# A change to a kernel

A Trainium2 kernel in Tile. Each change is traced through the code before it is run; then its result is given, and at the end why.

## The inputs

From the reference program:

~~~python
D_MODEL = 1024
BATCH = 1
SEQ = 1024
DEPTH = 1
GLA_HEADS = 4
GLA_DK = 64
GLA_DV = 128
GLA_RANK = 16
GLA_GATE_TEMP = 16.0
GLA_CHUNK = 64
GLA_WIDTH = GLA_HEADS * GLA_DV
DIFF_HEADS = 4
DIFF_DH = 64
DIFF_DV = 2 * DIFF_DH
DIFF_WIDTH = DIFF_HEADS * DIFF_DV
Q_BLOCK = 128
MIX_WIDTH = GLA_WIDTH + DIFF_WIDTH
REL_BUCKETS = 32
REL_MAX_DIST = 128
D_FF = 2816
CONV_WIDTH = 3
N_MOD = 6
EPS = 1e-6
IN_SIZES = (
    GLA_HEADS * GLA_DK,
    GLA_HEADS * GLA_DK,
    GLA_WIDTH,
    GLA_WIDTH,
    GLA_RANK,
    GLA_RANK,
    DIFF_HEADS * 2 * DIFF_DH,
    DIFF_HEADS * 2 * DIFF_DH,
    DIFF_WIDTH,
)
IN_TOTAL = sum(IN_SIZES)
kernel_name = "hymba_gla_diffattn_convffn_encoder"
_first_inputs = setup_inputs
_narrow_inputs = setup_inputs
~~~

The reference program's inputs, by name, type and shape:

~~~text
x: float32 [1, 1024, 1024]
c: float32 [1, 1024]
positions: int32 [1, 1024]
w_ada: float32 [1, 1024, 6144]
b_ada: float32 [1, 6144]
attn_norm_w: float32 [1, 1024]
w_in: float32 [1, 1024, 3104]
gla_dec_w_fwd: float32 [1, 16, 256]
gla_dec_b_fwd: float32 [1, 256]
gla_dec_w_bwd: float32 [1, 16, 256]
gla_dec_b_bwd: float32 [1, 256]
gla_norm_w: float32 [1, 512]
diff_lambda_q1: float32 [1, 64]
diff_lambda_k1: float32 [1, 64]
diff_lambda_q2: float32 [1, 64]
diff_lambda_k2: float32 [1, 64]
diff_norm_w: float32 [1, 128]
rel_bias_table: float32 [32, 4]
w_out: float32 [1, 1024, 1024]
ffn_norm_w: float32 [1, 1024]
w_up: float32 [1, 1024, 5632]
conv_w: float32 [1, 3, 5632]
conv_b: float32 [1, 5632]
w_down: float32 [1, 2816, 1024]
final_norm_w: float32 [1024]
~~~

## The kernel

This version passes the check below. Parts that the changes do not touch are left out, as marked.

~~~python
from contextlib import ExitStack
import concourse.bass as bass
import concourse.tile as tile
from concourse import mybir
from concourse.masks import make_identity
from concourse._compat import with_exitstack
F32 = mybir.dt.float32
F32R = mybir.dt.float32r
I32 = mybir.dt.int32
AF = mybir.ActivationFunctionType
ALU = mybir.AluOpType
AX = mybir.AxisListType
PSUM = bass.MemoryType.PSUM
P = 128
L = 1024
D = 1024
KT = D // P
NTT = L // P
TH = 512
GH = 4
DK = 64
DV = 128
DIFF_DV = 128
RANK = 16
CH = 64
NCH = L // CH
DH_HEADS = 4
BUCKETS = 32
DFF = 2816
NFT = DFF // P
EPS = 1e-6
LAM_INIT = 0.2
INV_SQRT = 0.125
TEMP = 16.0
OFF_QG, OFF_KG, OFF_VG, OFF_RG = 0, 256, 512, 1024
OFF_LRF = 1536
OFF_QD, OFF_KD, OFF_VD = 1568, 2080, 2592
NREL = 2 * L - 1
PITCH = 2 * L
FAST_HEAD = P * (PITCH + 1) + PITCH
GEN0 = DH_HEADS * FAST_HEAD
GEN_BLK = P * PITCH
SK_SIZE = GEN0 + DH_HEADS * NTT * GEN_BLK
STARTS = [-(1 << 24), -90, -63, -45, -31, -22, -15, -11, -7, -6, -5, -4, -3, -2, -1, 0,
          1, 2, 3, 4, 5, 6, 7, 8, 12, 16, 23, 32, 46, 64, 91]
BUCKET_AT = [15, 14, 13, 12, 11, 10, 9, 8, 7, 6, 5, 4, 3, 2, 1, 0,
             17, 18, 19, 20, 21, 22, 23, 24, 25, 26, 27, 28, 29, 30, 31]
def run_all(gen):
    for _ in gen:
        pass
class Filler:
    def __init__(self, gens):
        self.gens = list(gens)
    def step(self, n=1):
        while n > 0 and self.gens:
            try:
                next(self.gens[0])
                n -= 1
            except StopIteration:
                self.gens.pop(0)
    def drain(self):
        while self.gens:
            self.step()
@with_exitstack
def hymba_kernel(ctx, tc, ins, bounds, out):
    nc = tc.nc
    V, S, G, T = nc.vector, nc.scalar, nc.gpsimd, nc.tensor
# ... lines 68 to 70 left out
    w_out = ins["w_out"][0]
    w_up = ins["w_up"][0]
    w_down = ins["w_down"][0]
    cp = ctx.enter_context(tc.tile_pool(name="cp", bufs=1))
    sp = ctx.enter_context(tc.tile_pool(name="sp", bufs=2))
    pp = ctx.enter_context(tc.tile_pool(name="pp", bufs=1, space=PSUM))
    hp = ctx.enter_context(tc.tile_pool(name="hp", bufs=1))
    sk_t = tc.dram_tile([SK_SIZE], F32, name="sk")
    o_d = tc.dram_tile([2, 2, 2 * GH, P, TH], F32, name="o_d")
# ... lines 80 to 87 left out
    x1_d = tc.dram_tile([NTT, P, D], F32, name="x1_d")
    g_d = tc.dram_tile([NFT, P, L], F32, name="g_d")
    N_BIG, NW, N_SCR = 38, 6, {"half": 5, "sum": 4, "c1": 1}
    PAIR = [P, 2, TH]
    def big(name, dt=F32, shape=None, tag="big"):
        return hp.tile(shape or [P, L], dt, name=name, tag="big", bufs=N_BIG)
    def half(name, dt=F32, shape=None, tag="half"):
        return sp.tile(shape or [P, TH], dt, name=name, tag=tag, bufs=N_SCR[tag])
    def raw_tile(name, shape=None):
        return big(f"raw_{name}", F32, shape or [P, 4, 256])
    def w_tile(name, which, shape):
        return sp.tile(shape, F32R, name=f"w{which}_{name}", tag=f"w{which}", bufs=NW)
    def mm_ps(name, shape=None, tag="mm"):
        return pp.tile(shape or [P, TH], F32, name=name, tag=tag, bufs=2 if tag == "mm" else 1)
    def s_ps(name):
        return pp.tile([P, L], F32, name=name, tag="S", bufs=2)
    def small(name, n=1, bufs=4):
        return sp.tile([P, n], F32, name=name, tag=name.rstrip("0123456789_"), bufs=bufs)
    tsl = lambda i: slice(i * TH, (i + 1) * TH)
    psl = lambda i: slice(i * P, (i + 1) * P)
    F, B = slice(0, DK), slice(DK, P)
    ident = cp.tile([P, P], F32, name="ident")
    make_identity(nc, ident)
    ones = cp.tile([P, P], F32, name="ones")
    G.memset(ones, 1.0)
    inv_dv = cp.tile([P, P], F32, name="inv_dv")
    G.memset(inv_dv, 1.0 / DV)
    eps_c = cp.tile([P, 1], F32, name="eps_c")
    G.memset(eps_c, EPS)
    one_c = cp.tile([P, 1], F32, name="one_c")
    G.memset(one_c, 1.0)
    NPOS = 93
    pos_a = cp.tile([NPOS, 11], I32, name="pos_a")
    pos_b = cp.tile([NPOS, 11], I32, name="pos_b")
# ... lines 122 to 130 left out
    def load_x(t):
        xt[t] = big(f"x{t}")
        nc.sync.dma_start(out=xt[t], in_=x[psl(t), :])
    def load_ada(part, jj, tile_of, qs=(0, 1)):
        t = []
        for q in qs:
            w = tile_of(f"wada{part}_{jj}_{q}")
            nc.sync.dma_start(
                out=w,
                in_=w_ada[tsl(q), part * D + jj * 256: part * D + (jj + 1) * 256]
                .rearrange("(k p) n -> p k n", p=P))
            t.append(w)
        return t
# ... lines 144 to 147 left out
    for nm, src in (("a", pos_a), ("b", pos_b)):
        part_i = cp.tile([NPOS, 11], I32, name=f"part_i{nm}")
        hi_f = cp.tile([NPOS, 11], F32, name=f"hi_f{nm}")
        lo_f = cp.tile([NPOS, 11], F32, name=f"lo_f{nm}")
        V.tensor_scalar(out=part_i, in0=src, scalar1=16, scalar2=None, op0=ALU.arith_shift_right)
        V.tensor_copy(out=hi_f, in_=part_i)
        V.tensor_scalar(out=part_i, in0=src, scalar1=65535, scalar2=None, op0=ALU.bitwise_and)
        V.tensor_copy(out=lo_f, in_=part_i)
        hi_lo.append((hi_f, lo_f))
    dpos = cp.tile([NPOS, 11], F32, name="dpos")
    dlo = cp.tile([NPOS, 11], F32, name="dlo")
    V.tensor_tensor(out=dpos, in0=hi_lo[1][0], in1=hi_lo[0][0], op=ALU.subtract)
    V.tensor_tensor(out=dlo, in0=hi_lo[1][1], in1=hi_lo[0][1], op=ALU.subtract)
    V.scalar_tensor_tensor(out=dpos, in0=dpos, scalar=65536.0, in1=dlo, op0=ALU.mult, op1=ALU.add)
    V.tensor_scalar(out=dlo, in0=dpos, scalar1=1.0, scalar2=None, op0=ALU.not_equal)
    nmis = cp.tile([NPOS, 1], F32, name="nmis")
    V.tensor_reduce(out=nmis, in_=dlo, axis=AX.X, op=ALU.max)
    mis_ps = mm_ps("mis_ps")
    T.matmul(mis_ps[0:1, 0:1], nmis, ones[0:NPOS, 0:1], start=True, stop=True)
    flag_f = cp.tile([1, 1], F32, name="flag_f")
    V.tensor_scalar(out=flag_f, in0=mis_ps[0:1, 0:1], scalar1=0.5, scalar2=None, op0=ALU.is_gt)
    flag_i = cp.tile([1, 1], I32, name="flag_i")
    V.tensor_copy(out=flag_i, in_=flag_f)
# ... lines 171 to 181 left out
    cols = cp.tile([P, 64], F32, name="cols")
    cps = mm_ps("cols_ps")
    T.transpose(cps[:, 0:64], rows1, ident[0:64, 0:64])
    V.tensor_copy(out=cols, in_=cps[:, 0:64])
    attn_w, b_ada = cols[:, 8:16], cols[:, 16:64]
    silc = cp.tile([P, 8], F32, name="silc")
    S.activation(silc, cols[:, 0:8], AF.Exp, scale=-1.0)
    V.tensor_scalar(out=silc, in0=silc, scalar1=1.0, scalar2=None, op0=ALU.add)
    V.reciprocal(out=silc, in_=silc)
    V.tensor_tensor(out=silc, in0=silc, in1=cols[:, 0:8], op=ALU.mult)
    modc = cp.tile([P, 48], F32, name="modc")
    a_at = cp.tile([P, KT], F32, name="a_at")
    a_ff = cp.tile([P, KT], F32, name="a_ff")
    sh_at, sh_ff = modc[:, 0:8], modc[:, 24:32]
    def ada_acc(part, jj, tiles):
        acc = sp.tile([P, 256], F32, name=f"acc{part}_{jj}", tag="acc", bufs=2)
        for q in range(2):
            ada_half(acc, q, tiles[q])
        return acc
    def ada_half(acc, q, tile_):
        for k in range(4 * q, 4 * q + 4):
            w = tile_[:, k % 4, :]
            if k == 0:
                V.tensor_scalar(out=acc, in0=w, scalar1=silc[:, 0:1], scalar2=None, op0=ALU.mult)
            else:
                V.scalar_tensor_tensor(out=acc, in0=w, scalar=silc[:, k:k + 1], in1=acc,
                                       op0=ALU.mult, op1=ALU.add)
    def ada_cols(part, jj, tiles, acc, tag):
        ps = mm_ps(f"ada_ps{part}_{jj}", tag=tag)
        for b in range(2):
            if acc is None:
                for k in range(KT):
                    T.matmul(ps[:, b:b + 1], tiles[k // 4][:, k % 4, psl(b)], silc[:, k:k + 1],
                             start=(k == 0), stop=(k == KT - 1))
            else:
                T.matmul(ps[:, b:b + 1], acc[:, psl(b)], ones[:, 0:1], start=True, stop=True)
        c0 = part * 8 + 2 * jj
        V.tensor_tensor(out=modc[:, c0:c0 + 2], in0=ps[:, 0:2], in1=b_ada[:, c0:c0 + 2], op=ALU.add)
    def gen_ada(items):
        halves = [(part, jj, q) for part, jj in items for q in range(2)]
        load = lambda part, jj, q: load_ada(part, jj, raw_tile, (q,))[0]
# ... lines 223 to 225 left out
        for n, (part, jj, q) in enumerate(halves):
# ... lines 227 to 229 left out
            if q == 0:
                acc = sp.tile([P, 256], F32, name=f"acc{part}_{jj}", tag="acc", bufs=2)
# ... lines 232 to 236 left out
        ada_cols(*last, "mm")
    def gate_row(part, row):
        for j in range(KT):
            ps = mm_ps(f"gate_ps{part}_{j}")
            c = part * 8 + j
            T.matmul(ps[:, 0:P], modc[:, c:c + 1].to_broadcast([P, P]), ident, start=True, stop=True)
            S.copy(out=row[:, psl(j)], in_=ps[:, 0:P])
        return row
    def rstd_of(src, name, junk=None):
        if junk is None:
            junk = big(f"junk_{name}")
        ss = small(f"ss_{name}")
        S.activation(junk, src, AF.Square, accum_out=ss)
        lv = small(f"lv_{name}")
        S.activation(lv, ss, AF.Ln, scale=1.0 / D, bias=eps_c)
        rs = small(f"rs_{name}")
        S.activation(rs, lv, AF.Exp, scale=-0.5)
        return rs, junk
    def split(dst_hi, dst_lo, src, lo_eng):
        S.copy(out=dst_hi, in_=src)
        lo_eng.tensor_tensor(out=dst_lo, in0=src, in1=dst_hi.bitcast(F32), op=ALU.subtract)
    def f32_block(xn4, j, a_col, sh_col, dst, name, tag):
        ps = mm_ps(f"{name}_ps{j}", tag=tag)
        for i in range(4):
            T.transpose(ps[:, psl(i)], xn4[i][:, psl(j)], ident)
        V.tensor_scalar(out=dst, in0=ps, scalar1=a_col[:, j:j + 1], scalar2=sh_col[:, j:j + 1],
                        op0=ALU.mult, op1=ALU.add)
    def put(cb, blk, i, src, eng):
        if i % 2 == 0:
            cb[(blk, i // 2)] = [big(f"{blk}_{c}{i}", F32R, PAIR) for c in ("hi", "lo")]
        hi, lo = cb[(blk, i // 2)]
        split(hi[:, i % 2, :], lo[:, i % 2, :], src, eng)
    def sums_1(cb, i, b11, b12, eng):
        t1 = half(f"t1_{i}")
        V.tensor_tensor(out=t1, in0=b12, in1=b11, op=ALU.subtract)
        put(cb, "t1", i, t1, eng)
    def sums_2(cb, i, b11, b12, b21, b22, engs):
        V.tensor_tensor(out=b12, in0=b22, in1=b12, op=ALU.subtract)
        put(cb, "t3", i, b12, engs[0])
        V.tensor_tensor(out=b11, in0=b12, in1=b11, op=ALU.add)
        put(cb, "t2", i, b11, engs[1])
        V.tensor_tensor(out=b21, in0=b21, in1=b11, op=ALU.subtract)
        put(cb, "t4", i, b21, engs[2])
    tags = {"n": 0, "of": ("mm", "at", "mm", "o")}
    def strassen(cb, a, name, dst, done, nat=False):
        shape = [P, 2, 256] if nat else [P, TH]
        tps = range(2 if nat else 1)
        def block(src, n):
            res = []
            for c in tps:
                hi, lo = [w_tile(f"{name}{n}_{c}", x, [P, 2, 256] if nat else [P, 4, P]) for x in ("hi", "lo")]
                split(hi, lo, src[:, 2 * c:2 * c + 2, :] if nat else src, G)
                res.append((hi, lo))
            return res
        def prod(w, b, tp, n):
            tag = tags["of"][tags["n"] % len(tags["of"])]
            tags["n"] += 1
            ps = mm_ps(f"st_{name}{n}_{tp}", shape, tag)
            if not nat:
                hi, lo = w[0]
                for i in range(4):
                    bh, bl = cb[(b, i // 2)]
                    mm3(ps, hi[:, i, :], lo[:, i, :], bh[:, i % 2, :], bl[:, i % 2, :], i == 0, i == 3)
                return ps
            for e in range(2):
                for i in range(4):
                    bh, bl = cb[(b, i // 2)]
                    hi, lo = w[i // 2]
                    ts = psl(2 * tp + e)
                    mm3(ps[:, e, :], bh[:, i % 2, ts], bl[:, i % 2, ts], hi[:, i % 2, :], lo[:, i % 2, :],
                        i == 0, i == 3)
            return ps
        add = lambda o, p, q: V.tensor_tensor(out=o, in0=p, in1=q, op=ALU.add)
        sub = lambda o, p, q: V.tensor_tensor(out=o, in0=p, in1=q, op=ALU.subtract)
        def put_out(b, th, tp, p, q):
            o = dst(b, th, tp)
            add(o, p, q)
            done(b, th, tp, o)
        (a11, a12), (a21, a22) = a
        s1, s2 = [[half(f"s{i}_{name}_{tp}", F32, shape, "sum") for tp in tps] for i in range(2)]
        w = block(a11, 1)
        for tp in tps:
            S.copy(out=s1[tp], in_=prod(w, "b11", tp, 1))
            yield
        w = block(a12, 2)
        for tp in tps:
            put_out(0, 0, tp, prod(w, "b21", tp, 2), s1[tp])
            yield
        c1 = big(f"c1_{name}", F32, [P, 4, 256]) if nat else half(f"c1_{name}", F32, [P, 4, P], "c1")
        add(c1, a21, a22)
        sub(a21, a11, a21)
        sub(a11, c1, a11)
        w = block(a11, 6)
        sub(a12, a12, a11)
        for tp in tps:
            add(s1[tp], prod(w, "t2", tp, 6), s1[tp])
            yield
        w = block(a21, 7)
        for tp in tps:
            add(s2[tp], prod(w, "t3", tp, 7), s1[tp])
            yield
        w = block(c1, 5)
        for tp in tps:
            p5 = prod(w, "t1", tp, 5)
            put_out(1, 1, tp, p5, s2[tp])
            add(s1[tp], p5, s1[tp])
            yield
        w = block(a22, 4)
        for tp in tps:
            put_out(1, 0, tp, prod(w, "t4", tp, 4), s2[tp])
            yield
        w = block(a12, 3)
        for tp in tps:
            put_out(0, 1, tp, prod(w, "b22", tp, 3), s1[tp])
            yield
    def w_chunks(pieces, name, row=None):
        raw = raw_tile(name)
        for off, ap in pieces:
            nc.sync.dma_start(out=raw[:, :, off:off + ap.shape[2]], in_=ap)
        n = max(off + ap.shape[2] for off, ap in pieces)
        res = []
        for c in range(2):
            hi = w_tile(f"{name}_{c}", "hi", [P, 2, 256])
            lo = w_tile(f"{name}_{c}", "lo", [P, 2, 256])
            split(hi[:, :, 0:n], lo[:, :, 0:n], raw[:, 2 * c:2 * c + 2, 0:n], G)
            res.append((hi, lo))
        return res
    def w_rows(ap, row, name, mul_eng):
        raw = raw_tile(name, [P, 2, TH])
        nc.sync.dma_start(out=raw, in_=ap)
        res = []
        for i in range(2):
            hi = w_tile(f"{name}_{i}", "hi", [P, TH])
            lo = w_tile(f"{name}_{i}", "lo", [P, TH])
            mul_eng.tensor_tensor(out=raw[:, i, :], in0=raw[:, i, :], in1=row, op=ALU.mult)
            split(hi, lo, raw[:, i, :], G)
            res.append((hi, lo))
        return res
    def w_in_half(ranges, q, name):
        return w_chunks([(o, w_in[tsl(q), c0:c0 + n].rearrange("(k p) n -> p k n", p=P))
                         for o, c0, n in ranges], f"{name}_{q}")
    def w_in_unit(ranges, name):
        return w_in_half(ranges, 0, name) + w_in_half(ranges, 1, name)
    def wk(chunks, k):
        hi, lo = chunks[k // 2]
        return hi[:, k % 2, :], lo[:, k % 2, :]
    def mm3(ps, wh, wl, rh, rl, first, last):
        T.matmul(ps, wh, rh, start=first, stop=False)
        T.matmul(ps, wh, rl, start=False, stop=False)
        T.matmul(ps, wl, rh, start=False, stop=last)
    GQK = lambda pr: [(0, OFF_QG + pr * P, P), (P, OFF_KG + pr * P, P)]
    def xn_in_place(t):
        junk = half(f"sqx{t}").bitcast(mybir.dt.bfloat16)
        rs, _ = rstd_of(xt[t], f"xa{t}", junk)
        V.tensor_scalar(out=xt[t], in0=xt[t], scalar1=rs, scalar2=None, op0=ALU.mult)
    hb = {}
    hf = {}
    def blk(j, th):
        return f"b{j // 4 + 1}{th + 1}"
    def h_of(j, th):
        hi, lo = hb[(blk(j, th), j % 4 // 2)]
        return hi[:, j % 2, :], lo[:, j % 2, :]
    def h_blocks(jj):
# ... lines 400 to 402 left out
        V.scalar_tensor_tensor(out=a_at[:, js], in0=modc[:, 8 + 2 * jj:10 + 2 * jj], scalar=1.0,
                               in1=attn_w[:, js], op0=ALU.add, op1=ALU.mult)
        for th in range(2):
            if jj == 0 and th == 1:
                for t in range(4, NTT):
                    xn_in_place(t)
# ... lines 409 to 413 left out
        for i in (2 * jj % 4, 2 * jj % 4 + 1):
            if jj < 2:
                sums_1(hb, i, hf[(i, 0)], hf[(i, 1)], V)
            else:
                sums_2(hb, i, hf[(i, 0)], hf[(i, 1)], hf[(i + 4, 0)], hf[(i + 4, 1)], (V, G, V))
    JJ = (0, 2, 1, 3)
    def g0_blocks(jj):
        for j in (2 * jj, 2 * jj + 1):
            hi, lo = wk(g0, j)
            for th in range(2):
                for m in range(2):
                    mm3(g0_ps[m][:, tsl(th)], hi[:, psl(m)], lo[:, psl(m)], *h_of(j, th), j == 0, j == KT - 1)
    rows2 = half("rows2")[0:17, 0:P]
    lam_r = half("lam_r", F32, [P, 4, DK], "sum")[0:1]
    tabr = cp.tile([2 * BUCKETS, DH_HEADS], F32, name="tabr")
    bnd = cp.tile([2 * BUCKETS, 2], F32, name="bnd")
    def load_smalls():
        for rs_, nm in ((slice(0, 8), "ffn_norm_w"), (slice(8, 12), "gla_norm_w"), (slice(12, 13), "diff_norm_w")):
            nc.sync.dma_start(out=rows2[rs_], in_=vec(ins[nm][0]))
        for i, nm in enumerate(("gla_dec_b_fwd", "gla_dec_b_bwd")):
            nc.sync.dma_start(out=rows2[13:17, i * DK:(i + 1) * DK], in_=ins[nm][0].rearrange("(h d) -> h d", d=DK))
        for i, nm in enumerate(("diff_lambda_q1", "diff_lambda_k1", "diff_lambda_q2", "diff_lambda_k2")):
            nc.sync.dma_start(out=lam_r[:, i, :], in_=ins[nm])
        for i in range(2):
            nc.sync.dma_start(out=tabr[i * BUCKETS:(i + 1) * BUCKETS], in_=tab_in)
        nc.sync.dma_start(out=bnd, in_=bounds)
# ... lines 440 to 464 left out
    for th in range(2):
# ... lines 466 to 470 left out
    def evac_gqk(ps, pr, which, th):
        o = half(f"gqk{pr}_{which}_{th}")
        S.copy(out=o, in_=ps)
        nc.sync.dma_start(out=gqk_d[which, pr, :, tsl(th)], in_=o)
    for th in range(2):
# ... lines 476 to 479 left out
        for th in range(2):
            evac_gqk(g0_ps[m][:, tsl(th)], 0, m, th)
    cols2 = cp.tile([P, 17], F32, name="cols2")
    cps = mm_ps("cols2_ps")
    T.transpose(cps[:, 0:17], rows2, ident[0:17, 0:17])
    V.tensor_copy(out=cols2, in_=cps[:, 0:17])
# ... lines 486 to 488 left out
        V.tensor_scalar(out=tabr, in0=tabr, scalar1=-1.0, scalar2=None, op0=ALU.mult)
        S.copy(out=tabs, in_=tabr.unsqueeze(2).to_broadcast([2 * BUCKETS, DH_HEADS, P]))
        lo_sl = slice(BUCKETS, 2 * BUCKETS)
        V.tensor_tensor(out=tabs[lo_sl],
                        in0=tabr[lo_sl].unsqueeze(2).to_broadcast([BUCKETS, DH_HEADS, P]),
                        in1=tabs[lo_sl].bitcast(F32), op=ALU.subtract)
# ... lines 495 to 517 left out
    def load_bias(h, qb):
        t = big(f"bias{h}_{qb}")
        f_off = h * FAST_HEAD + (L - 1) - P * qb
        g_off = GEN0 + (h * NTT + qb) * GEN_BLK
        off = nc.s_assert_within(f_off + gen * (g_off - f_off), 0, SK_SIZE - GEN_BLK,
                                 skip_runtime_bounds_check_because="both offsets are constants of the shapes")
        src = sk_t[bass.ds(off, GEN_BLK)].rearrange("(p r) -> p r", r=PITCH)[:, 0:L]
        nc.sync.dma_start(out=t, in_=src)
        return t
    lam_p = half("lam_p", F32, [P, 2, DK], "sum")[0:1]
    V.tensor_tensor(out=lam_p, in0=lam_r[:, 0::2, :], in1=lam_r[:, 1::2, :], op=ALU.mult)
    lam_s = cp.tile([1, 2], F32, name="lam_s")
    V.tensor_reduce(out=lam_s, in_=lam_p, axis=AX.X, op=ALU.add)
    S.activation(lam_s, lam_s, AF.Exp)
    lam_v = cp.tile([1, 1], F32, name="lam_v")
    V.scalar_tensor_tensor(out=lam_v, in0=lam_s[:, 0:1], scalar=LAM_INIT, in1=lam_s[:, 1:2],
                           op0=ALU.add, op1=ALU.subtract)
    lam_ps = mm_ps("lam_ps")
    T.matmul(lam_ps[:, 0:1], ones[0:1, :], lam_v, start=True, stop=True)
    nlam = cp.tile([P, 1], F32, name="nlam")
    V.tensor_scalar(out=nlam, in0=lam_ps[:, 0:1], scalar1=-1.0, scalar2=None, op0=ALU.mult)
    dw08 = cp.tile([P, 1], F32, name="dw08")
    V.tensor_scalar(out=dw08, in0=diff_w, scalar1=1.0 - LAM_INIT, scalar2=None, op0=ALU.mult)
    def w_in_blocks(cols, name):
        a = [[None, None], [None, None]]
        for q in range(2):
            if cols[0][1] == P:
                raw = raw_tile(f"{name}_{q}")
                halves = [raw[:, :, 0:P], raw[:, :, P:2 * P]]
            else:
                halves = [raw_tile(f"{name}_{q}{b}") for b in range(2)]
            for b, (c0, n) in enumerate(cols):
                nc.sync.dma_start(out=halves[b], in_=w_in[tsl(q), c0:c0 + n].rearrange("(k p) n -> p k n", p=P))
                a[b][q] = halves[b]
        return a
    def gen_gqk(pr):
        def done(b, th, tp, o):
            nc.sync.dma_start(out=gqk_d[b, pr, :, tsl(th)], in_=o)
        a = w_in_blocks([(OFF_QG + pr * P, P), (OFF_KG + pr * P, P)], f"gqk{pr}")
        return lambda: strassen(hb, a, f"gqk{pr}", lambda b, th, tp: half(f"gqk{pr}_{b}_{th}"), done)
# ... lines 558 to 577 left out
    def gen_gr(pr):
        def done(b, th, tp, u):
            r = half(f"gr{pr}_{b}_{th}")
            S.activation(r, u, AF.Abs)
            S.activation(r, r, AF.Exp, scale=-1.0)
            S.activation(r, r, AF.Ln, bias=one_c)
            V.scalar_tensor_tensor(out=r, in0=u, scalar=0.0, in1=r, op0=ALU.min, op1=ALU.subtract)
            S.activation(r, r, AF.Exp)
            G.tensor_tensor(out=r, in0=r, in1=u, op=ALU.mult)
            nc.sync.dma_start(out=r_d[2 * pr + b, :, tsl(th)], in_=r)
        a = w_in_blocks([(OFF_RG + pr * 256, P), (OFF_RG + pr * 256 + P, P)], f"gr{pr}")
        return lambda: strassen(hb, a, f"gr{pr}", lambda b, th, tp: half(f"gr_u{pr}_{b}_{th}"), done)
    def gen_v(off, name, done):
        a = w_in_blocks([(off, 256), (off + 256, 256)], name)
        return lambda: strassen(hb, a, name, lambda b, th, tp: half(f"{name}_{b}_{th}_{tp}", F32, [P, 2, 256]), done, True)
    def gv_done(b, th, tp, o):
        t0 = 4 * th + 2 * tp
        for i in range(2):
            nc.sync.dma_start(out=v_d[2 * b + i, :, t0:t0 + 2, :], in_=o[:, :, psl(i)])
    def vd_done(b, th, tp, o):
        nc.sync.dma_start(out=vd_d[b, th, :, 2 * tp:2 * tp + 2, :], in_=o)
    vd = {}
    kd = {}
    def load_vd(pr):
        vd[pr] = [big(f"vd{pr}_{g}", shape=[P, 4, 256]) for g in range(2)]
        for g in range(2):
            nc.sync.dma_start(out=vd[pr][g], in_=vd_d[pr, g])
    def load_k(h):
        kd[h] = [big(f"k{h}_{m}", F32R) for m in range(2)]
        for m in range(2):
            nc.sync.dma_start(out=kd[h][m].bitcast(F32), in_=k_d[h, m])
# ... lines 609 to 613 left out
        rs = half(f"rsn_{name}", tag=htag)
        S.activation(rs, ms, AF.Ln, bias=eps_c)
        S.activation(rs, rs, AF.Exp, scale=-0.5)
        V.scalar_tensor_tensor(out=rs, in0=o_ps, scalar=w_col, in1=rs, op0=ALU.mult, op1=ALU.mult)
        if r_t is not None:
            G.tensor_tensor(out=rs, in0=rs, in1=r_t, op=ALU.mult)
        hi = half(f"ohi_{name}", F32R, tag=htag)
        lo = half(f"olo_{name}", F32R, tag=htag)
# ... lines 622 to 629 left out
    def att_load(h, qb):
        if qb % 2 == 0:
            q_of[(h, qb)] = q_of[(h, qb + 1)] = q = big(f"q{h}_{qb}", F32R, [P, 4, 256])
            nc.sync.dma_start(out=q.bitcast(F32), in_=q_d[h, :, :, qb * P:qb * P + 256].rearrange("m p n -> p m n"))
        b_of[(h, qb)] = load_bias(h, qb)
# ... lines 635 to 655 left out
        V.reciprocal(out=f, in_=zs[1])
        V.scalar_tensor_tensor(out=f, in0=zs[0], scalar=nlam, in1=f, op0=ALU.mult, op1=ALU.mult)
# ... lines 658 to 672 left out
        r0 = small(f"ra_{h}_{qb}")
        V.reciprocal(out=r0, in_=zs[0])
        aT_of[(h, qb)] = (aT, r0)
    def att_out(h, qb):
        th, i = qb // 4, qb % 4
# ... lines 678 to 680 left out
        aT, r0 = aT_of.pop((h, qb))
# ... lines 682 to 684 left out
        V.tensor_scalar(out=on[:, i, :], in0=o_ps, scalar1=r0, scalar2=None, op0=ALU.mult)
        if i < 3:
            return
        junk = small(f"osq_{h}_{qb}", P, 1)
# ... lines 689 to 693 left out
        ps = mm_ps(f"oT_ps{h}_{th}", [P, 4, P], "at")
        for j in range(4):
            T.transpose(ps[:, j, :], on[:, j, :], ident)
        hi = half(f"dhi{h}_{th}", F32R, [P, 4, P], "sum")
        lo = half(f"dlo{h}_{th}", F32R, [P, 4, P], "sum")
        S.activation(hi, ps, AF.Copy, scale=dw08)
        V.scalar_tensor_tensor(out=lo, in0=ps, scalar=dw08, in1=hi.bitcast(F32), op0=ALU.mult, op1=ALU.subtract)
        nc.sync.dma_start(out=o_d[th, 0, GH + h], in_=hi.bitcast(F32).rearrange("p a b -> p (a b)"))
        nc.sync.dma_start(out=o_d[th, 1, GH + h], in_=lo.bitcast(F32).rearrange("p a b -> p (a b)"))
    dc_all = cp.tile([P, GH, NCH], F32, name="dc_all")
    dc_sh = cp.tile([P, GH, NCH], F32, name="dc_sh")
# ... lines 705 to 732 left out
        V.tensor_scalar(out=la, in0=la, scalar1=0.0, scalar2=None, op0=ALU.min)
        G.tensor_tensor(out=la, in0=la, in1=ab, op=ALU.subtract)
        yield
        V.tensor_tensor_scan(out=ab[F], data0=rm[F], data1=la[F], initial=0.0, op0=ALU.mult, op1=ALU.add)
        V.tensor_tensor_scan(out=ab[B, ::-1], data0=rm[B, ::-1], data1=la[B, ::-1], initial=0.0,
                             op0=ALU.mult, op1=ALU.add)
# ... lines 739 to 741 left out
        V.tensor_copy(out=dc_all[F, h, :], in_=eqv[F, :, CH - 1])
        V.tensor_copy(out=dc_all[B, h, :], in_=eqv[B, :, 0])
        V.tensor_copy(out=dc_sh[F, h, 1:NCH], in_=dc_all[F, h, 0:NCH - 1])
        V.tensor_copy(out=dc_sh[B, h, 0:NCH - 1], in_=dc_all[B, h, 1:NCH])
# ... lines 746 to 756 left out
    def gla_mask_consts():
# ... lines 758 to 766 left out
        mf = cp.tile([P, P], I32, name="mf")
        mb = cp.tile([P, P], I32, name="mb")
        V.tensor_copy(out=mf, in_=mf_f)
        V.tensor_copy(out=mb, in_=mb_f)
        att2 = cp.tile([P, 4, P], F32, name="att2")
        G.memset(att2, 0.0)
        return mf, mb, att2
    def gla_tile(what, h, shape=None):
        return big(f"g{what}{h}", F32, shape)
    gla_of = {}
    def gen_gla_state(h):
        k2, vt, q2 = gla_tile("k", h), gla_tile("v", h, [P, NTT, P]), gla_tile("q", h)
        nc.sync.dma_start(out=k2, in_=g2_d[h, 1])
        nc.sync.dma_start(out=vt, in_=v_d[h])
        nc.sync.dma_start(out=q2, in_=g2_d[h, 0])
        dc = dc_all[:, h, :]
        st = [gla_tile(f"s{e}", h, [P, NCH // 2, P]) for e in range(2)]
        G.memset(st[0][F, 0, :], 0.0)
        G.memset(st[1][B, NCH // 2 - 1, :], 0.0)
        q3 = gla_tile("d", h)
        G.tensor_tensor(out=q3.rearrange("p (n c) -> p n c", c=CH), in0=q2.rearrange("p (n c) -> p n c", c=CH),
                        in1=dc_sh[:, h, :].unsqueeze(2).to_broadcast([P, NCH, CH]), op=ALU.mult)
        for g in range(2):
            kn = half(f"kn{h}_{g}", shape=[P, 4, P])
            kps = mm_ps(f"kn_ps{h}_{g}", [P, 4, P])
            for i in range(4):
                T.transpose(kps[:, i, :], k2[:, psl(4 * g + i)], ident)
            S.copy(out=kn, in_=kps)
            for e in range(2):
                ups = mm_ps(f"u_ps{h}_{g}_{e}", [P, 4, P])
                es = slice(e * DK, (e + 1) * DK)
                for i in range(4):
                    T.matmul(ups[:, i, :], kn[es, i, :], vt[es, 4 * g + i, :], start=True, stop=True)
                n0 = 8 * g + e
                i1 = 3 if n0 + 7 == NCH else 4
                i0 = 1 if n0 == 0 else 0
                m0 = 4 * g + e
                S.copy(out=st[1 - e][F, m0:m0 + i1, :], in_=ups[F, 0:i1, :])
                m0 = 4 * g + e - 1 + i0
                S.copy(out=st[1 - e][B, m0:4 * g + e + 3, :], in_=ups[B, i0:4, :])
            yield
        gla_of[h] = (k2, vt, q2, q3, st)
    def gen_gla_scan(h):
        st = gla_of[h][4]
        dc = dc_all[:, h, :]
        slot = lambda half_, n: st[n % 2][half_, n // 2, :]
        for n in range(1, NCH - 1):
            m = NCH - 1 - n
            for half_, a, b, d in ((F, n, n + 1, n - 1), (B, m, m - 1, m + 1)):
                V.scalar_tensor_tensor(out=slot(half_, b), in0=slot(half_, a), scalar=dc[half_, d:d + 1],
                                       in1=slot(half_, b), op0=ALU.mult, op1=ALU.add)
            if n == NCH // 2:
                yield
        yield
    def gen_gla_out(h, gmc):
        mf, mb, att2 = gmc
        k2, vt, q2, q3, st = gla_of.pop(h)
        r_t = gla_tile("r", h)
        nc.sync.dma_start(out=r_t, in_=r_d[h])
        for th in range(2):
            pf = mm_ps(f"pf{h}_{th}", [P, 4, P])
            pb = mm_ps(f"pb{h}_{th}", [P, 4, P])
            for i in range(4):
                cs = psl(4 * th + i)
                T.matmul(pf[:, i, :], k2[F, cs], q2[F, cs], start=True, stop=True)
                T.matmul(pb[:, i, :], k2[B, cs], q2[B, cs], start=True, stop=True)
            at = att2
            V.copy_predicated(at, mf.unsqueeze(1).to_broadcast([P, 4, P]), pf)
            V.copy_predicated(at, mb.unsqueeze(1).to_broadcast([P, 4, P]), pb)
            o_ps = mm_ps(f"go{h}_{th}")
            for i in range(4):
                tt = 4 * th + i
                T.matmul(o_ps[:, psl(i)], vt[:, tt, :], at[:, i, :], start=True, stop=False)
                for e in range(2):
                    n = 2 * tt + e
                    T.matmul(o_ps[:, i * P + e * CH:i * P + (e + 1) * CH], st[n % 2][:, n // 2, :],
                             q3[:, n * CH:(n + 1) * CH], start=False, stop=(e == 1))
            head_norm(o_ps, gla_w[:, h:h + 1], h, th, r_t[:, tsl(th)], f"g{h}_{th}", "half", "mm")
            yield
    def gen_conv():
        rr = ins["conv_w"][0].rearrange("t (f p) -> (t f) p", p=P)
# ... lines 848 to 851 left out
        nc.sync.dma_start(out=rows3[1][44:88], in_=cb)
        yield
        yield
        for i in range(2):
            ps = mm_ps(f"cw_ps{i}")
            T.transpose(ps[:, 0:88], rows3[i], ident[0:88, 0:88])
            V.tensor_copy(out=cw[:, 88 * i:88 * (i + 1)], in_=ps[:, 0:88])
        yield
    cw = cp.tile([P, 176], F32, name="cw")
    def gen_pre():
        gdc = gla_decay_consts()
        for h in range(GH):
            yield from gen_gla_pre(h, gdc)
    pre = Filler([gen_pre(), gen_conv()])
    ada = Filler([gen_ada([(part, jj) for part in (2, 4, 3, 5) for jj in range(4)])])
    gqk = lambda pr: (lambda: gen_gqk(pr))
    qk = lambda h: (lambda: gen_qk(h))
    gr = lambda pr: (lambda: gen_gr(pr))
    v_ = lambda off, name, done: (lambda: gen_v(off, name, done))
    units = [(gqk(1), None, None), (qk(0), pre, 1), (qk(1), pre, 1), (qk(2), pre, 1),
             (v_(OFF_VD, "vd", vd_done), ada, 1), (v_(OFF_VG, "gv", gv_done), ada, 1),
             (qk(3), ada, 1), (gr(0), ada, 1), (gr(1), ada, 1)]
    def first_loads():
        load_vd(0)
        load_k(0)
        att_load(0, 0)
    nxt = units[0][0]()
    for n, (_, beside, steps) in enumerate(units):
        run = nxt()
        for i, _ in enumerate(run):
            if i == (9 if 4 <= n <= 5 else 2):
                after = units[n + 1][0]() if n + 1 < len(units) else first_loads()
            if n == 0 and i == 3:
                bias_tables()
            if beside is not None:
                beside.step(steps)
        nxt = after
    pre.drain()
    ada.drain()
    V.scalar_tensor_tensor(out=a_ff, in0=modc[:, 32:40], scalar=1.0, in1=ffn_w, op0=ALU.add, op1=ALU.mult)
    gmc = gla_mask_consts()
    def att_seq(seq, side):
        for i in range(len(seq) + 1):
            if i + 1 < len(seq):
                att_load(*seq[i + 1])
            if i < len(seq):
                att_probs(*seq[i])
            if i > 0:
                att_T(*seq[i - 1], False)
                side(i - 1)
                att_out(*seq[i - 1])
    h2b = {}
    h2f = {}
    def gen_wout(th):
        oh_tile = lambda n: big(n, F32R, PAIR)
        ts = range(4 * th, 4 * th + 4)
        oT = {}
        for hp2 in range(GH):
            for c in range(2):
                t = oh_tile(f"oT{th}_{hp2}_{c}")
                nc.sync.dma_start(out=t.bitcast(F32), in_=o_d[th, c, 2 * hp2:2 * hp2 + 2].rearrange("k p n -> p k n"))
                oT[(hp2, c)] = t
        x1 = {}
        for t in ts:
            x1[t] = big(f"x1_{t}")
            nc.sync.dma_start(out=x1[t], in_=x[psl(t), :])
        xn4 = []
        for kg in range(2):
            for d in range(2):
                wo = []
                for c in range(2):
                    k0 = 4 * kg + 2 * c
                    wo += w_rows(w_out[k0 * P:(k0 + 2) * P, tsl(d)].rearrange("(k p) n -> p k n", p=P),
                                 g_a[0][:, tsl(d)], f"wo{th}_{d}_{kg}_{c}", V)
                yield
                for t in ts:
                    ps = mm_ps(f"wo_ps{d}_{kg}_{t}")
                    for i in range(4):
                        k = 4 * kg + i
                        hi, lo = wo[i]
                        mm3(ps, oT[(k // 2, 0)][:, k % 2, psl(t % 4)], oT[(k // 2, 1)][:, k % 2, psl(t % 4)],
                            hi, lo, i == 0, i == 3)
                    V.tensor_tensor(out=x1[t][:, tsl(d)], in0=x1[t][:, tsl(d)], in1=ps, op=ALU.add)
                    if d == 1 and kg == 1:
                        nc.sync.dma_start(out=x1_d[t], in_=x1[t])
                        junk = half(f"sqf{t}").bitcast(mybir.dt.bfloat16)
                        rs, _ = rstd_of(x1[t], f"f{t}", junk)
                        V.tensor_scalar(out=x1[t], in0=x1[t], scalar1=rs, scalar2=None, op0=ALU.mult)
                        xn4.append(x1[t])
                    yield
        tag = lambda j: "mm" if th == 0 else "at" if j % 2 else "o"
        if th == 0:
            for j in range(KT):
                if j % 2 == 0:
                    h2f[j // 2] = big(f"h2f{j}", F32, PAIR)
                f = h2f[j // 2][:, j % 2, :]
                f32_block(xn4, j, a_ff, sh_ff, f, f"h2{th}", tag(j))
                put(h2b, f"b{j // 4 + 1}1", j % 4, f, G if j % 2 else V)
                yield
            return
        for i in range(KT // 2):
            b12, b22 = half(f"b12_{i}"), half(f"b22_{i}")
            f32_block(xn4, i, a_ff, sh_ff, b12, f"h2{th}", tag(0))
            f32_block(xn4, i + 4, a_ff, sh_ff, b22, f"h2{th}", tag(1))
            b11, b21 = h2f[i // 2][:, i % 2, :], h2f[2 + i // 2][:, i % 2, :]
            sums_1(h2b, i, b11, b12, G)
            sums_2(h2b, i, b11, b12, b21, b22, (G, V, V))
            put(h2b, "b22", i, b22, G)
    load_vd(1)
    NQ = NTT // 2
    seq = [(h, NQ * half_ + q) for half_ in range(2) for h in range(DH_HEADS) for q in range(NQ)]
    gla = Filler([gen_gla_state(0), gen_gla_scan(0), gen_gla_state(1), gen_gla_out(0, gmc), gen_gla_scan(1),
                  gen_gla_state(2), gen_gla_out(1, gmc), gen_gla_scan(2), gen_gla_state(3), gen_gla_out(2, gmc),
                  gen_gla_scan(3), gen_gla_out(3, gmc)])
    wout = Filler([gen_wout(0)])
    g_a = []
    def side(i):
        if i % 4 == 2 and i + 2 < len(seq):
            load_k(seq[i + 2][0])
        if i == 14:
            g_a.append(gate_row(2, big("g_a")))
        if i < 16:
            gla.step(2 if i % 2 else 1)
        else:
            gla.drain()
            wout.step(2)
    att_seq(seq, side)
    wout.drain()
    run_all(gen_wout(1))
    def up_load(f):
        raw = []
        for q in range(2):
            r = raw_tile(f"up{f}_{q}")
            for b in range(2):
                nc.sync.dma_start(out=r[:, :, psl(b)],
                                  in_=w_up[tsl(q), b * DFF + f * P: b * DFF + (f + 1) * P]
                                  .rearrange("(k p) n -> p k n", p=P))
            raw.append(r)
        return raw
    def up_tile(f, raw):
        a = [[raw[q][:, :, psl(b)] for q in range(2)] for b in range(2)]
        u = [big(f"u{f}_{b}") for b in range(2)]
        nxt = None
        for i, _ in enumerate(strassen(h2b, a, f"up{f}_", lambda b, th, tp: u[b][:, tsl(th)], lambda *_: None)):
            if i == 2 and f + 1 < NFT:
                nxt = up_load(f + 1)
        tt = []
        for b in (1, 0):
            ci = b * NFT + f
            t = big(f"cv{f}_{b}")
            S.activation(t, u[b], AF.Identity, scale=cw[:, 44 + ci:45 + ci], bias=cw[:, 132 + ci:133 + ci])
            V.scalar_tensor_tensor(out=t[:, 1:L], in0=u[b][:, 0:L - 1], scalar=cw[:, ci:ci + 1], in1=t[:, 1:L],
                                   op0=ALU.mult, op1=ALU.add)
            V.scalar_tensor_tensor(out=t[:, 0:L - 1], in0=u[b][:, 1:L], scalar=cw[:, 88 + ci:89 + ci],
                                   in1=t[:, 0:L - 1], op0=ALU.mult, op1=ALU.add)
            tt.append(t)
        S.activation(tt[1], tt[1], AF.Silu)
        V.tensor_tensor(out=tt[0], in0=tt[0], in1=tt[1], op=ALU.mult)
        nc.sync.dma_start(out=g_d[f], in_=tt[0])
        return nxt
    def g_tiles(f):
        ghi, glo = big(f"g_hi{f}", F32R), big(f"g_lo{f}", F32R)
        if f < 2:
            for th in range(2):
                g = half(f"g{f}_{th}")
                nc.sync.dma_start(out=g, in_=g_d[f, :, tsl(th)])
                split(ghi[:, tsl(th)], glo[:, tsl(th)], g, V)
            return ghi, glo
        g = big(f"g{f}")
        nc.sync.dma_start(out=g, in_=g_d[f])
        split(ghi, glo, g, G)
        return ghi, glo
    def down_group(fs, last):
        n = len(fs)
        for t in range(4 if not x1 else 0):
            x1.append(big(f"x1b_{t}"))
            nc.sync.dma_start(out=x1[t], in_=x1_d[t])
        gts = {f: g_tiles(f) for f in fs}
        for t in range(len(x1), NTT):
            x1.append(big(f"x1b_{t}"))
            nc.sync.dma_start(out=x1[t], in_=x1_d[t])
        if last:
            tc.keep_in_program_order(S.preload_act_table_set("natural_log_exp_and_others"))
            fin_w = big("fin_w")
            S.dma_start(out=fin_w, in_=ins["final_norm_w"].unsqueeze(0).to_broadcast([P, D]))
        for d in range(2):
            wd = []
            for c in range(n // 2):
                r0 = fs[2 * c] * P
                wd += w_rows(w_down[r0:r0 + 2 * P, tsl(d)].rearrange("(k p) n -> p k n", p=P),
                             g_f[:, tsl(d)], f"wd{fs[0]}_{d}_{c}", V)
            for t in range(NTT):
                ps = mm_ps(f"dn_ps{fs[0]}_{d}_{t}", tag=("mm", "at", "mm", "o")[t % 4])
                for i, f in enumerate(fs):
                    hi, lo = wd[i]
                    gh, gl = gts[f]
                    mm3(ps, gh[:, psl(t)], gl[:, psl(t)], hi, lo, i == 0, i == n - 1)
                V.tensor_tensor(out=x1[t][:, tsl(d)], in0=x1[t][:, tsl(d)], in1=ps, op=ALU.add)
                if last and d == 1:
                    rs, junk = rstd_of(x1[t], f"o{t}")
                    V.scalar_tensor_tensor(out=junk, in0=x1[t], scalar=rs, in1=fin_w, op0=ALU.mult, op1=ALU.mult)
                    nc.sync.dma_start(out=out[0, psl(t), :], in_=junk)
    groups = [[0, 1], [2, 3, 4, 5], [6, 7, 8, 9], [10, 11, 12, 13], [14, 15, 16, 17], [18, 19, 20, 21]]
    raw = up_load(0)
    for f in range(NFT):
        if f == NFT - 2:
            g_f = gate_row(5, big("g_f"))
        raw = up_tile(f, raw)
    x1 = []
    for fs in groups:
        down_group(fs, fs is groups[-1])
def general_bias(tc, big, cp, posr, tab_in, sk_t):
    nc = tc.nc
    V = nc.vector
    pk = big("gb_pk", I32)
    nc.sync.dma_start(out=pk, in_=posr.to_broadcast([P, L]))
    pq = cp.tile([P, NTT], I32, name="gb_pq")
# ... lines 1069 to 1072 left out
    V.tensor_scalar(out=tabb, in0=tabb, scalar1=-1.0, scalar2=None, op0=ALU.mult)
    def parts(src, i, hf, lf):
        V.tensor_scalar(out=i, in0=src, scalar1=16, scalar2=None, op0=ALU.arith_shift_right)
        V.tensor_copy(out=hf, in_=i)
        V.tensor_scalar(out=i, in0=src, scalar1=65535, scalar2=None, op0=ALU.bitwise_and)
        V.tensor_copy(out=lf, in_=i)
    kh, kl, lo, hi, w = [big(f"gb_{n}") for n in ("kh", "kl", "lo", "hi", "w")]
    bs = [big(f"gb_b{h}") for h in range(DH_HEADS)]
    parts(pk, lo.bitcast(I32), kh, kl)
    qi = cp.tile([P, NTT], I32, name="gb_qi")
    qh = cp.tile([P, NTT], F32, name="gb_qh")
    ql = cp.tile([P, NTT], F32, name="gb_ql")
    parts(pq, qi, qh, ql)
    for qb in range(NTT):
        V.tensor_scalar(out=lo, in0=kl, scalar1=ql[:, qb:qb + 1], scalar2=None, op0=ALU.subtract)
        V.tensor_scalar(out=hi, in0=kh, scalar1=qh[:, qb:qb + 1], scalar2=None, op0=ALU.subtract)
        V.tensor_scalar(out=w, in0=lo, scalar1=0.0, scalar2=None, op0=ALU.is_lt)
        V.scalar_tensor_tensor(out=lo, in0=w, scalar=65536.0, in1=lo, op0=ALU.mult, op1=ALU.add)
        V.tensor_tensor(out=hi, in0=hi, in1=w, op=ALU.subtract)
        V.tensor_scalar(out=w, in0=hi, scalar1=32767.5, scalar2=None, op0=ALU.is_gt)
        V.scalar_tensor_tensor(out=hi, in0=w, scalar=-65536.0, in1=hi, op0=ALU.mult, op1=ALU.add)
        V.tensor_scalar(out=w, in0=hi, scalar1=-32768.5, scalar2=None, op0=ALU.is_lt)
        V.scalar_tensor_tensor(out=hi, in0=w, scalar=65536.0, in1=hi, op0=ALU.mult, op1=ALU.add)
        V.scalar_tensor_tensor(out=hi, in0=hi, scalar=65536.0, in1=lo, op0=ALU.mult, op1=ALU.add)
        m = w.bitcast(I32)
        for h in range(DH_HEADS):
            V.tensor_copy(out=bs[h], in_=tabb[:, BUCKET_AT[0], h:h + 1].to_broadcast([P, L]))
        for i in range(1, len(STARTS)):
            V.tensor_scalar(out=m, in0=hi, scalar1=STARTS[i] - 0.5, scalar2=None, op0=ALU.is_gt)
            for h in range(DH_HEADS):
# ... lines 1103 to 1107 left out
_INS = ["x", "c", "positions", "w_ada", "b_ada", "attn_norm_w", "w_in", "gla_dec_w_fwd", "gla_dec_b_fwd",
        "gla_dec_w_bwd", "gla_dec_b_bwd", "gla_norm_w", "diff_lambda_q1", "diff_lambda_k1", "diff_lambda_q2",
        "diff_lambda_k2", "diff_norm_w", "rel_bias_table", "w_out", "ffn_norm_w", "w_up", "conv_w", "conv_b",
        "w_down", "final_norm_w"]
def bucket_bounds():
    import numpy as np
    b = np.zeros((2 * BUCKETS, 2), np.float32)
    b[:, 0] = 1e9
    b[:, 1] = 1e9
    for i, (s, k) in enumerate(zip(STARTS, BUCKET_AT)):
        e = STARTS[i + 1] if i + 1 < len(STARTS) else 1 << 24
        for r in (0, BUCKETS):
            b[r + k] = (s - 0.5, e - 0.5)
    return b
def kernel(**inputs):
    import numpy as _np
    import concourse.bacc as _bacc
    from concourse import mybir as _mybir
    from concourse.bass_utils import run_bass_kernel_spmd as _run
    nc = _bacc.Bacc("TRN2", target_bir_lowering=False, num_devices=1)
    arrays, aps = {}, {}
    for name in _INS:
        a = _np.ascontiguousarray(inputs[name])
        arrays[f"in_{name}_dram"] = a
        aps[name] = nc.dram_tensor(f"in_{name}_dram", a.shape, _mybir.dt.from_np(a.dtype), kind="ExternalInput").ap()
    bnd = bucket_bounds()
    arrays["in_bounds_dram"] = bnd
    b_ap = nc.dram_tensor("in_bounds_dram", bnd.shape, _mybir.dt.from_np(bnd.dtype), kind="ExternalInput").ap()
    o_ap = nc.dram_tensor("out_0_dram", (1, L, D), F32, kind="ExternalOutput").ap()
# ... lines 1137 to 1141 left out
~~~

## The check

Each version is built for the chip and then run in the instruction-level simulator with its race detector on. The run must end, and the outputs must be finite and agree with the reference within bounds. A version can fail by a data race, a semaphore race, a deadlock, NaN or inf, wrong values, a read of memory that it has not written, or a refusal by the build. The simulator fills memory that was never written with NaN and refuses most reads of bytes that still belong to an earlier tile. Tile gives a tile its slot at its first write; tiles of one tag take their slots in the order in which the code first writes them, while other ready work may be reordered; a deadlock over slots is found when the kernel is built. The race detector takes semaphore waits and drains, with what follows from them, as order. Queue order serves between TensorE's matmuls and transposes, except in the row-tile case below; on another engine it does not order a compute instruction's write after an earlier compute instruction's read, whatever the distance. It also counts as data races, when nothing orders them, two engines on one PSUM bank and 32-partition quadrant, reads included; two matmuls from different row tiles of one tiling mode into one bank and quadrant; and two Pool instructions in which different Q7 cores both read or both write the same 16 partitions, the cores being counted from each operand's start partition. A wait on an engine's compute instruction covers its earlier compute instructions. Most reads of SBUF or PSUM bytes last written under another tensor's name are refused, padding included.

## Change 1, to the kernel above

~~~diff
--- before.py
+++ after.py
@@ -361,9 +361,11 @@
             split(hi[:, :, 0:n], lo[:, :, 0:n], raw[:, 2 * c:2 * c + 2, 0:n], G)
             res.append((hi, lo))
         return res
-    def w_rows(ap, row, name, mul_eng):
+    def rows_load(ap, name):
         raw = raw_tile(name, [P, 2, TH])
-        nc.sync.dma_start(out=raw, in_=ap)
+        nc.sync.dma_start(out=raw, in_=ap.rearrange("(k p) n -> p k n", p=P))
+        return raw
+    def rows_split(raw, row, name, mul_eng):
         res = []
         for i in range(2):
             hi = w_tile(f"{name}_{i}", "hi", [P, TH])
@@ -905,40 +907,45 @@
     def gen_wout(th):
         oh_tile = lambda n: big(n, F32R, PAIR)
         ts = range(4 * th, 4 * th + 4)
-        oT = {}
-        for hp2 in range(GH):
-            for c in range(2):
-                t = oh_tile(f"oT{th}_{hp2}_{c}")
-                nc.sync.dma_start(out=t.bitcast(F32), in_=o_d[th, c, 2 * hp2:2 * hp2 + 2].rearrange("k p n -> p k n"))
-                oT[(hp2, c)] = t
+        parts = [(kg, d) for kg in range(2) for d in range(2)]
+        def load(kg, d):
+            return [rows_load(w_out[k * P:(k + 2) * P, tsl(d)], f"wo{th}_{d}_{k}") for k in (4 * kg, 4 * kg + 2)]
+        raws = load(*parts[0])
         x1 = {}
         for t in ts:
             x1[t] = big(f"x1_{t}")
             nc.sync.dma_start(out=x1[t], in_=x[psl(t), :])
+        yield
         xn4 = []
-        for kg in range(2):
-            for d in range(2):
-                wo = []
-                for c in range(2):
-                    k0 = 4 * kg + 2 * c
-                    wo += w_rows(w_out[k0 * P:(k0 + 2) * P, tsl(d)].rearrange("(k p) n -> p k n", p=P),
-                                 g_a[0][:, tsl(d)], f"wo{th}_{d}_{kg}_{c}", V)
+        for n, (kg, d) in enumerate(parts):
+            if d == 0:
+                oT = {}
+                for hp2 in (2 * kg, 2 * kg + 1):
+                    for c in range(2):
+                        oT[(hp2, c)] = t = oh_tile(f"oT{th}_{hp2}_{c}")
+                        nc.sync.dma_start(out=t.bitcast(F32),
+                                          in_=o_d[th, c, 2 * hp2:2 * hp2 + 2].rearrange("k p n -> p k n"))
+            wo = []
+            for c in range(2):
+                wo += rows_split(raws[c], g_a[0][:, tsl(d)], f"wo{th}_{d}_{kg}_{c}", V)
+            if n + 1 < len(parts):
+                raws = load(*parts[n + 1])
+            yield
+            for t in ts:
+                ps = mm_ps(f"wo_ps{d}_{kg}_{t}")
+                for i in range(4):
+                    k = 4 * kg + i
+                    hi, lo = wo[i]
+                    mm3(ps, oT[(k // 2, 0)][:, k % 2, psl(t % 4)], oT[(k // 2, 1)][:, k % 2, psl(t % 4)],
+                        hi, lo, i == 0, i == 3)
+                V.tensor_tensor(out=x1[t][:, tsl(d)], in0=x1[t][:, tsl(d)], in1=ps, op=ALU.add)
+                if d == 1 and kg == 1:
+                    nc.sync.dma_start(out=x1_d[t], in_=x1[t])
+                    junk = half(f"sqf{t}").bitcast(mybir.dt.bfloat16)
+                    rs, _ = rstd_of(x1[t], f"f{t}", junk)
+                    V.tensor_scalar(out=x1[t], in0=x1[t], scalar1=rs, scalar2=None, op0=ALU.mult)
+                    xn4.append(x1[t])
                 yield
-                for t in ts:
-                    ps = mm_ps(f"wo_ps{d}_{kg}_{t}")
-                    for i in range(4):
-                        k = 4 * kg + i
-                        hi, lo = wo[i]
-                        mm3(ps, oT[(k // 2, 0)][:, k % 2, psl(t % 4)], oT[(k // 2, 1)][:, k % 2, psl(t % 4)],
-                            hi, lo, i == 0, i == 3)
-                    V.tensor_tensor(out=x1[t][:, tsl(d)], in0=x1[t][:, tsl(d)], in1=ps, op=ALU.add)
-                    if d == 1 and kg == 1:
-                        nc.sync.dma_start(out=x1_d[t], in_=x1[t])
-                        junk = half(f"sqf{t}").bitcast(mybir.dt.bfloat16)
-                        rs, _ = rstd_of(x1[t], f"f{t}", junk)
-                        V.tensor_scalar(out=x1[t], in0=x1[t], scalar1=rs, scalar2=None, op0=ALU.mult)
-                        xn4.append(x1[t])
-                    yield
         tag = lambda j: "mm" if th == 0 else "at" if j % 2 else "o"
         if th == 0:
             for j in range(KT):
@@ -957,6 +964,7 @@
             sums_1(h2b, i, b11, b12, G)
             sums_2(h2b, i, b11, b12, b21, b22, (G, V, V))
             put(h2b, "b22", i, b22, G)
+            yield
     load_vd(1)
     NQ = NTT // 2
     seq = [(h, NQ * half_ + q) for half_ in range(2) for h in range(DH_HEADS) for q in range(NQ)]
@@ -964,20 +972,27 @@
                   gen_gla_state(2), gen_gla_out(1, gmc), gen_gla_scan(2), gen_gla_state(3), gen_gla_out(2, gmc),
                   gen_gla_scan(3), gen_gla_out(3, gmc)])
     wout = Filler([gen_wout(0)])
+    wout1 = Filler([gen_wout(1)])
     g_a = []
     def side(i):
         if i % 4 == 2 and i + 2 < len(seq):
             load_k(seq[i + 2][0])
-        if i == 14:
+        if i == 12:
             g_a.append(gate_row(2, big("g_a")))
         if i < 16:
-            gla.step(2 if i % 2 else 1)
-        else:
+            gla.step(2)
+        if i == 14:
+            wout.step(1)
+        if i >= 16:
             gla.drain()
-            wout.step(2)
+            wout.step(WS)
+            if not wout.gens and n1[0] < 11:
+                wout1.step(2 if n1[0] < 10 else 1)
+                n1[0] += 2
+    WS = 3
+    n1 = [0]
     att_seq(seq, side)
     wout.drain()
-    run_all(gen_wout(1))
     def up_load(f):
         raw = []
         for q in range(2):
@@ -988,13 +1003,10 @@
                                   .rearrange("(k p) n -> p k n", p=P))
             raw.append(r)
         return raw
-    def up_tile(f, raw):
+    def gen_up(f, raw):
         a = [[raw[q][:, :, psl(b)] for q in range(2)] for b in range(2)]
         u = [big(f"u{f}_{b}") for b in range(2)]
-        nxt = None
-        for i, _ in enumerate(strassen(h2b, a, f"up{f}_", lambda b, th, tp: u[b][:, tsl(th)], lambda *_: None)):
-            if i == 2 and f + 1 < NFT:
-                nxt = up_load(f + 1)
+        yield from strassen(h2b, a, f"up{f}_", lambda b, th, tp: u[b][:, tsl(th)], lambda *_: None)
         tt = []
         for b in (1, 0):
             ci = b * NFT + f
@@ -1008,7 +1020,7 @@
         S.activation(tt[1], tt[1], AF.Silu)
         V.tensor_tensor(out=tt[0], in0=tt[0], in1=tt[1], op=ALU.mult)
         nc.sync.dma_start(out=g_d[f], in_=tt[0])
-        return nxt
+        yield
     def g_tiles(f):
         ghi, glo = big(f"g_hi{f}", F32R), big(f"g_lo{f}", F32R)
         if f < 2:
@@ -1038,8 +1050,8 @@
             wd = []
             for c in range(n // 2):
                 r0 = fs[2 * c] * P
-                wd += w_rows(w_down[r0:r0 + 2 * P, tsl(d)].rearrange("(k p) n -> p k n", p=P),
-                             g_f[:, tsl(d)], f"wd{fs[0]}_{d}_{c}", V)
+                nm = f"wd{fs[0]}_{d}_{c}"
+                wd += rows_split(rows_load(w_down[r0:r0 + 2 * P, tsl(d)], nm), g_f[:, tsl(d)], nm, V)
             for t in range(NTT):
                 ps = mm_ps(f"dn_ps{fs[0]}_{d}_{t}", tag=("mm", "at", "mm", "o")[t % 4])
                 for i, f in enumerate(fs):
@@ -1052,11 +1064,20 @@
                     V.scalar_tensor_tensor(out=junk, in0=x1[t], scalar=rs, in1=fin_w, op0=ALU.mult, op1=ALU.mult)
                     nc.sync.dma_start(out=out[0, psl(t), :], in_=junk)
     groups = [[0, 1], [2, 3, 4, 5], [6, 7, 8, 9], [10, 11, 12, 13], [14, 15, 16, 17], [18, 19, 20, 21]]
-    raw = up_load(0)
+    ups = [Filler([gen_up(f, up_load(f))]) for f in range(2)]
+    first = [ups[0], ups[0], ups[1], ups[1]]
+    while wout1.gens:
+        wout1.step(1)
+        if h2b.get(("t4", 0)) is not None and first:
+            first.pop(0).step(1)
     for f in range(NFT):
         if f == NFT - 2:
             g_f = gate_row(5, big("g_f"))
-        raw = up_tile(f, raw)
+        up = ups[f]
+        up.step(2)
+        if f + 1 == len(ups) and f + 1 < NFT:
+            ups.append(Filler([gen_up(f + 1, up_load(f + 1))]))
+        up.drain()
     x1 = []
     for fs in groups:
         down_group(fs, fs is groups[-1])
~~~

### Trace

1. The diff, in order.
   - `w_rows` becomes `rows_load` (a DMA into a `big` tile) plus `rows_split` (multiply, split into `whi`/`wlo`).
   - `gen_wout`: weight raws prefetched one part ahead, `oT` loaded per `kg` (4 tiles instead of 8), a yield after the `x1` loads.
   - The `th == 1` tail gains a yield per `i`.
   - `wout1` is added. `g_a` moves to `i == 12`, `gla` steps by 2, `wout` starts at 14 and then runs by 3, and `wout1` is capped by `n1`.
   - `up_tile` becomes `gen_up`, with two primed before `wout1` ends.
   - `down_group` calls the new pair.
   - Main tags touched: `big` (38 slots), `whi`/`wlo` (6), `half` (5), `sum` (4), `c1` (1), PSUM `mm`/`at`/`o`.

2. Operands of `rows_load`. `w_out[k*P:(k+2)*P, tsl(d)]` is [256, 512], rearranged to [128, 2, 512], which matches `raw_tile(name, [P, 2, TH])`. For `w_down`, `r0:r0+2*P` gives the same shape. The multiply and split lines are unchanged. `load(kg, d)` returns two raws, each giving two pairs, so `wo[0..3]` matches k = 4kg..4kg+3. The index order agrees with the old one.

3. Is `g_a[0]` present at its first read? `side(12)` appends it. `side(14)` runs `wout.step(1)`, which ends at the yield before `rows_split`. The first read is in `side(16)`. Present.

4. GLA pacing. Each state, scan and out generator yields twice: 3*2*4 = 24 steps. At 2 per side, sides 0 to 11 run them all. Generator order is unchanged, so `gla_of` is filled before each pop. Boundaries now fall on generator ends, with up to 12 GLA `big` tiles held rather than 13. No pressure is added.

5. Does `wout` read `o_d[0]` too early? `att_seq` calls `side(i-1)` before `att_out(seq[i-1])`. At `side(16)`, `att_out` of items 0 to 15 is traced, covering heads 0 to 3 with qb 0 to 3. `gla.drain()` comes first. The `oT` DMAs come after the first yield, so none runs at `side(14)`. The reads follow the writes in code order, and Tile puts the semaphore between them. The DMA page requires just such a wait, since queue order alone does not order a DMA's read after an earlier DMA's write.

6. Does `wout1` read diff heads of `o_d[1]` too early? Their last writer is `att_out(seq[31])`, after `side(31)`.
   - `wout` yields 1 + 4*5 + 8 = 29 times. One is used at side 14. Sides 16 to 24 take 27. Side 25 takes the last and then meets StopIteration, so `wout.gens` is empty.
   - `wout1` then steps 2 in sides 25, 26, 27, 28 and 29 (`n1` 2..10) and 1 in side 30 (`n1` 12), 11 in all.
   - Its yields: #1 loads, #2 prep n=0, #3-6, #7 prep n=1, #8-11. Prep n=2, where `hp2` is 2, 3 (rows 4 to 7), is step 12.
   - Step 12 is taken in the `while wout1.gens` loop after `att_seq`. The cap of 11 is exact. Rows 0 to 3, read at n=0, are GLA heads, drained by side 16.

7. `big` slots while `wout1` meets attention. Held: `g_a` 1, `h2f` 4, `h2b` 8, `x1` 4, `oT` 4, raws 2 = 23. Printed attention tiles at that point: `vd[1]` 2 (`vd[0]` has its last use at item 23), k 2, q 1, bias 1, giving 29. What att_probs and att_T hold is left out; 9 slots remain for it.

8. Priming of the ups. `("t4", 0)` is put at i=0 of the tail. Then `ups[0]` steps after i=0 and i=1, and `ups[1]` after i=2 and i=3. Step 1 uses `b11`, step 2 uses `b21`; both were put for all j by `gen_wout(0)`. The sums alter the f32 `h2f` tiles, not the split tiles the products read. Blocks t2, t3, t1, t4 and b22 are first needed in the third and later steps, after `wout1` ends. No unwritten read.

9. `big` slots in the tail at i=2, in code order: `x1` 4 (still read at i=3), `h2f[1]` and `h2f[3]` 2, `h2b` b11/b21 8, the five blocks of pair 0 10, up raws 4, `u0_0` 1 = 29. Pair 1 adds t1, t3, t2, t4, b22: 10, total 39. That is one above 38. Does this lock?

10. The 39th is the `lo` of `("b22", 1)`, written by Pool. It needs some tile's release. The nearest candidates are the four `x1`, whose last readers are the transposes of `f32_block(xn4, 3, ...)` and `(7)`. These read `x1` and `ident` and write PSUM tags `o` and `at`. Earlier holders of those tags are the i=2 blocks, evacuated to `b12_2`/`b22_2`, and strassen products, evacuated into `s1` of tag `sum`. `ups[1]`'s first step first-writes only `whi`, `wlo`, `sum` and PSUM tiles. Nothing between needs a new `big` tile or reads `("b22", 1)`. So those transposes are ready work that may be scheduled past the waiting write, and all four `x1` slots come free. No cycle exists in the dependencies; only a strictly in-order builder would stop.

11. Step 9 stands as pressure, not as a cycle. After i=3: `h2b` 28, raws 4, `u0_0`, `u1_0` = 34. Up 0 adds `u0_1`: 35. Its raws are dead before `cv0_1` and `cv0_0`, so 35 again. For f=1, `up_load(2)` follows `up.step(2)`: 28 + 2 + 1 + 2 = 33, with `u1_1` 34. With `g_f` near the end: 28 + 2 + 2 + 2 + 1 = 35. Fits.

12. Other tags. `sum`: `s1` of up0, `s1` of up1, `s2` of up0: 3 of 4. `c1` is first written in each up's third step, up 0 drained before up 1 takes it. `whi`: each block is consumed by its own product. `half`: `b12`, `b22`, `t1` at a time, 3 of 5. Growth is nil elsewhere.

13. The up loop. `ups` has length 2 at f=0, so nothing is appended; at f=1 up 2 is appended, and so on to f=20 appending 21; f=21 stops at `f + 1 < NFT`. Every `g_d[f]` is stored before `down_group` loads it. `raw` is no longer referenced. PSUM tags are tile-managed, so sharing `at`/`o` between `f32_block` and products causes no bank conflict.

14. Weighing. Data order and indices hold. The riskiest new access is the step-12 load of `o_d[1]` rows 4 to 7, closed by `n1[0] < 11` with `step(2 if n1[0] < 10 else 1)`. The remaining risk is a slot deadlock at the 39th `big` tile, which the reorderable transposes should release. The forecast is a pass, with a deadlock as the alternative.

Verdict before the run: it passes the check (chance of passing: 74 in 100).

### Result

The version passed the check.

## Why change 1 passed

A near version produced NaN or inf:

~~~text
NonfiniteError: o_d_70 has 65536 nan elements, 50%
~~~

From that version to this one:

~~~diff
--- before.py
+++ after.py
@@ -987,7 +987,9 @@
             gla.drain()
             wout.step(WS)
-            if not wout.gens and i >= 26:
-                wout1.step(2)
+            if not wout.gens and n1[0] < 11:
+                wout1.step(2 if n1[0] < 10 else 1)
+                n1[0] += 2
     WS = 3
+    n1 = [0]
     att_seq(seq, side)
     wout.drain()
~~~

The place where the change could most easily break is the load of `o_d[th, c, 2 * hp2:2 * hp2 + 2]` in `gen_wout(1)`. `att_seq` calls `side(i - 1)` before `att_out(*seq[i - 1])`, so `side(31)` is traced before the last diff head, (3, 7), writes row `GH + h` = 7 of `o_d[1]`. `gen_wout(1)` reaches that row in its 12th step, where `kg` becomes 1 and `hp2` is 2 and 3.

In the passing version `wout` is used up in `side(25)`. `wout1` then takes 2 steps in each of sides 25 to 29 and 1 in side 30. That is 11 steps, and `n1[0] < 11` stops the rest until `while wout1.gens`, after `att_seq`. Tile can order a read after a write only if the code issues the write first.

The near version stepped 2 in each of sides 26 to 31, which is 12. Its 12th step fell in `side(31)`, before row 7 was written. The tile for rows 6 and 7 has 128 × 2 × 512 = 131072 elements. One row is 65536, the "50%" of the message, while row 6 was already stored. The rule is the check's own: memory never written holds NaN.

The trace in hindsight. The forecast was right. Step 6 decided it: 29 yields in `wout`, `wout1` starting in side 25, a cap of exactly 11, and step 12 left until after `att_seq`. The near version's message confirms that this boundary is the real one.

Steps 9 and 10 left a doubt: 39 `big` tiles against 38 slots, with release resting on the transposes for `i == 3` being scheduled past the waiting write. The pass settles that this build finds no deadlock there; it does not show the order chosen. Step 7 rested partly on left-out lines of `att_probs` and `att_T` for the 9 remaining slots; the build's success settles that too. Behaviour on a chip is not run.

To carry over. When a generator's steps are interleaved with the loop that produces its input, count its yields up to each load and place that step against the last producing call. Here a callback traced just before the final `att_out` left a margin of one step.
